# A change to a kernel

A Trainium2 kernel in raw Bass. Each change is traced through the code before it is run; then its result is given, and at the end why.

## The inputs

From the reference program:

~~~python
D_MODEL = 1024
BATCH = 1
SEQ = 512
DEPTH = 2
D_MLSTM = D_MODEL
N_MLSTM_HEADS = 4
MLSTM_HEAD_DIM = D_MLSTM // N_MLSTM_HEADS
D_CONV = D_MODEL
N_CONV_GROUPS = 8
D_MIX = D_MLSTM + D_CONV
D_IN_PROJ = 2 * D_MLSTM + 2 * D_CONV
MLSTM_CONV_K = 4
CONFORMER_CONV_K = 31
CHUNK = 128
D_FF = 4 * D_MODEL
N_ADA = 6
EPS = 1e-6
DEPTH_2 = 1
HEAD_DIM = 64
A_HEADS = 8
A_KV_HEADS = 2
IDX_HEADS = 8
IDX_DIM = 64
TOPK_MAX = 256
B_HEADS = 8
B_KV_HEADS = 2
WINDOW = 128
Q_BLOCK = 128
D_FF_2 = 4 * D_MODEL
ROPE_THETA = 10000.0
RMS_EPS = 1e-6
LN_EPS = 1e-6
A_Q = A_HEADS * HEAD_DIM
A_KV = A_KV_HEADS * HEAD_DIM
IDX_Q = IDX_HEADS * IDX_DIM
B_Q = B_HEADS * HEAD_DIM
B_KV = B_KV_HEADS * HEAD_DIM
SPLIT_SIZES = (A_Q, A_KV, A_KV, IDX_Q, IDX_DIM, IDX_HEADS, B_Q, B_KV, B_KV, D_MODEL, D_MODEL)
D_IN = sum(SPLIT_SIZES)
_drawn_inputs = setup_inputs
def setup_inputs(seed=0):
    out = dict(first_inputs(seed))
    for name, value in second_inputs(seed + 1).items():
        if name != "x":
            out[name + "_2"] = value
    return out
def setup_inputs(seed=0):
    import zlib
    import numpy as np
    out = dict(_drawn_inputs(seed))
    spreads = {}
    factors = {'b_conv_m': 4.332,
     'g_mh': 3.299,
     'b_dw': 3.629,
     'b_cn': 6.398,
     'attn_norm_w_2': 5.682,
     'idx_k_norm_w_2': 8.0,
     'idx_k_norm_b_2': 8.0,
     'sinks_2': 33.28,
     'mlp_norm_w_2': 3.331,
     'final_norm_w_2': 8.011}
    for name, (base, spread) in spreads.items():
        noise = np.random.default_rng([zlib.crc32(name.encode()), seed]).standard_normal(out[name].shape)
        drawn = base * np.exp(spread * noise) if base else spread * noise
        out[name] = __import__('jax').numpy.asarray(drawn.astype(out[name].dtype))
    for name, factor in factors.items():
        out[name] = (out[name] * factor).astype(out[name].dtype)
    return out
~~~

## The kernel

This version passes the check below. Parts that the changes do not touch are left out, as marked.

~~~python
from contextlib import ExitStack
import numpy as np
import concourse.bass as bass
from concourse import mybir
ALU = mybir.AluOpType
ACT = mybir.ActivationFunctionType
F32 = mybir.dt.float32
F32R = mybir.dt.float32r
P = 128
T = 512
D = 1024
NT = D // P
# ... lines 13 to 28 left out
I_GLU, I_XM, I_V, I_Q, I_K, I_GATE, I_Z, I_OUT, I_FF = 0, 16, 24, 26, 28, 30, 32, 40, 56
# ... lines 30 to 36 left out
V_BADA, V_GPREM, V_GPOSTM, V_GPREF, V_GPOSTF, V_BCM, V_GMH, V_BDW, V_GCN, V_BCN = 0, 48, 56, 64, 72, 80, 88, 96, 104, 112
V_WCM, V_WDW = 128, 160
PARAM_DMAS = 15
class Signal:
    def __init__(self, sem, layer=0, group=0):
        self.sem, self.layer, self.group = sem, layer, group
# ... lines 43 to 52 left out
class Steps:
    def __init__(self, eng, sem):
        self.eng, self.sem, self.n, self.loops, self.began = eng, sem, 0, [], []
    def did(self, instruction):
        instruction.then_inc(self.sem, 1)
        self.n += 1
        return self.n
    def wait(self, n=None):
        v = self.n if n is None else n
        for register, per in self.loops:
            v = register * per + v
        self.eng.wait_ge(self.sem, v)
# ... lines 65 to 67 left out
    def leave(self, times):
        _, per = self.loops.pop()
# ... lines 70 to 127 left out
LAYER = layer_plan()
# ... lines 129 to 135 left out
J_OUT = J_BRANCH + 8
J_FF = J_OUT + 8
# ... lines 138 to 167 left out
SECOND = second_plan()
USED_FIRST = 2 * RING
def program(nc, w, out):
    ctx = ExitStack()
    with ctx:
# ... lines 173 to 176 left out
        def sem(name):
            return ctx.enter_context(nc.semaphore(name))
# ... lines 179 to 200 left out
        ident = sb("ident", [P, P])
        ones = sb("ones", [P, P])
        upper = sb("upper", [P, P])
        cols = sb("cols", [P, T])
# ... lines 205 to 210 left out
        scale = sb("scale", [P, 4 * NT])
        shift = sb("shift", [P, 2 * NT])
# ... lines 213 to 225 left out
        PM = [ps(f"side{i}") for i in range(4)]
# ... lines 227 to 242 left out
        one_row = ones[0:HEADS, 0:1].to_broadcast([HEADS, T])
# ... lines 244 to 281 left out
        done = Signal(sem("product_done"), LAYER.used[-1], 2 * FF_CHUNKS)
# ... lines 283 to 290 left out
        cols_done = Signal(sem("param_columns_done"), 1)
        ada_loaded = [Signal(sem(f"ada_loaded{b}"), 0, 16 * ADA_GROUP) for b in range(2)]
        ada_used = Signal(sem("ada_used"), 0, ADA_GROUP)
# ... lines 294 to 300 stand in the diff
        x_ready = Signal(sem("x_ready"), 16)
        hv_ready = Signal(sem("h_value_ready"), 16)
        hh_ready = Signal(sem("h_high_ready"), 16)
# ... lines 304 to 396 left out
        dve_sem = sem("vector_steps")
# ... lines 398 to 406 left out
        def square(m, t):
            return tile(SH if m == 1 else SF, t)
        def wait(eng, place, signal, n):
            eng.wait_ge(signal.sem, place.value(signal, n))
# ... lines 411 to 427 left out
        def _(sp):
# ... lines 429 to 431 left out
            def load(plan, i, src, dst=None):
# ... lines 433 to 435 left out
                sp.dma_start(slot if dst is None else dst(slot), src).then_inc(loaded[chunk_slot(i)].sem, 16)
# ... lines 437 to 466 left out
            for l in range(LAYERS):
# ... lines 468 to 471 left out
                def param(dst, src):
                    sp.dma_start(dst, src).then_inc(params_loaded.sem, 16)
# ... lines 474 to 484 left out
                for p in range(4):
                    load_pair(LAYER, I_GLU + 4 * p, w_in, 0, 3 * D + p * CW)
                    load_pair(LAYER, I_GLU + 4 * p + 2, w_in, 0, 2 * D + p * CW, load_params if p == 0 else None)
                    if l == 0:
                        load_ada(l, unit_cols(ADA_FIRST + p), ADA_FIRST + p)
                for p in range(4):
                    load_pair(LAYER, I_XM + 2 * p, w_in, 0, p * CW)
                for i0, name in ((I_V, "w_v"), (I_Q, "w_q"), (I_K, "w_k")):
                    for c in range(2):
                        load(LAYER, i0 + c, w[name][l, 2 * c:2 * c + 2].rearrange("h (k p) e -> p (h k) e", p=P))
                for c, (r0, r1) in enumerate(((0, 2048), (2048, 3072))):
                    n = (r1 - r0) // T
                    load(LAYER, I_GATE + c,
                         w["w_gates"][l, r0:r1, :].rearrange("(a p h) g -> p a (h g)", p=P, h=HEADS),
                         lambda slot: gate_weights(slot, n))
                for p in range(4):
                    load_pair(LAYER, I_Z + 2 * p, w_in, 0, D + p * CW)
                def w_out(r, c):
                    return w["w_out"][l, r:r + KC * P, c:c + CW]
                for p in range(4):
                    load_pair(LAYER, I_OUT + 2 * p, w_out, D, p * CW)
                for p in range(4):
                    load_pair(LAYER, I_OUT + 8 + 2 * p, w_out, 0, p * CW)
# ... lines 508 to 511 left out
                with sp.Fori(0, FF) as g:
                    place = Place(l, g)
                    load_group(LAYER, I_FF,
# ... lines 515 to 523 left out
            for p, (col, n) in enumerate(PROJ):
                if n == CW:
                    load_pair(SECOND, 2 * p, w_in_2(n), 0, col)
                else:
                    for kh in range(2):
                        load(SECOND, 2 * p + kh, rows_of(w_in_2(n)(kh * KC * P, col)), lambda slot: slot[:, :, 0:n])
# ... lines 530 to 540 left out
            for p in range(4):
                for b, name in enumerate(("w_branch_a_2", "w_branch_b_2")):
                    load(SECOND, J_BRANCH + 2 * p + b, rows_of(w[name][0, :, p * CW:(p + 1) * CW]))
            for p in range(4):
                load_pair(SECOND, J_OUT + 2 * p, lambda r, c: w["w_out_2"][0, r:r + KC * P, c:c + CW], 0, p * CW)
            with sp.Fori(0, FF) as g:
                place = Place(LAYERS, g)
                load_group(SECOND, J_FF,
# ... lines 549 to 557 left out
        def _(pool):
            pool.memset(ones[:], 1.0).then_inc(pool_sem, 1)
            pool.memset(ident[:], 0.0).then_inc(pool_sem, 1)
# ... lines 561 to 565 left out
            pool.affine_select(out=ident[:], in_=ident[:], compare_op=ALU.not_equal, fill=1.0, base=0,
# ... lines 567 to 576 left out
            def low_part(place, plan, i):
                if i in plan.plain:
                    return
                n = plan.width.get(i, CW)
                s = chunk_slot(i)
# ... lines 582 to 592 stand in the diff
                    self.added = 0
                def add(self, place, n):
                    for u in range(self.added, min(self.added + n, TAPS)):
                        t = SHARED + u % SHARES
# ... lines 597 to 599 left out
                            wait(pool, place, tap_used, u + 1 - SHARES)
                        wait(pool, place, tap_ready, u + 1)
                        pool.tensor_tensor(tile(SC, t), tile(SC, t), tap[u % 4], ALU.add).then_inc(tap_used.sem, 1)
                    self.added = min(self.added + n, TAPS)
# ... lines 604 to 610 stand in the diff
                taps.add(place, 12)
                for i in range(I_Z, I_OUT + AHEAD):
                    low_part(place, LAYER, i)
                    taps.add(place, 4)
                for hd in range(HEADS):
                    low_part(place, LAYER, I_OUT + AHEAD + hd)
                    wait(pool, place, sqn_ready, 2 * hd + 2)
                    pool.tensor_tensor(head_square(2 * hd), head_square(2 * hd), head_square(2 * hd + 1),
# ... lines 619 to 644 stand in the diff
            def high_part(place, plan, i):
                if i in plan.plain:
                    return
# ... lines 648 to 651 left out
            class Ahead:
                def __init__(self, plan, made):
                    self.plan, self.made = plan, made
                def of(self, place, i, last=None):
                    upto = i + AHEAD + 1
                    if last is not None:
# ... lines 658 to 664 left out
            def deviation(place, sums, n, signal):
                act.activation(root[:, 0:sums.shape[1]], sums, ACT.Sqrt, bias=eps_col,
                               scale=1.0 / n).then_inc(signal.sem, 1)
            def norm_stats(place, m, src, ready):
                for t in range(NT):
                    ready(t)
                    act.activation(square(m, t), src(t), ACT.Square).then_inc(sq_ready.sem, 1)
# ... lines 672 to 674 left out
            def split_high(place, n, move=None):
                for t in range(NT):
                    wait(act, place, hv_ready, 8 * n + t + 1)
                    if move is not None:
# ... lines 679 to 682 left out
            def mlp_group(place, plan, ahead, i0, o0, sums=None, last=None):
# ... lines 684 to 692 left out
                if sums is None:
# ... lines 694 to 706 left out
            class Taps:
                def __init__(self):
                    self.made = 0
                def first(self, place):
                    for t in range(SHARED, NT):
                        wait_taken(act, place, o_glua(t))
                        act.activation(tile(SC, t), gated(t, 0, T), ACT.Identity, bias=cols[:, V_BDW + t:V_BDW + t + 1],
                                       scale=cols[:, V_WDW + t:V_WDW + t + 1]).then_inc(tap_first.sem, 1)
                def make(self, place, n):
                    for u in range(self.made, min(self.made + n, TAPS)):
# ... lines 717 to 720 left out
                        act.activation(tap[u % 4], gated(t, k, T), ACT.Identity,
                                       scale=cols[:, at:at + 1]).then_inc(tap_ready.sem, 1)
# ... lines 723 to 726 left out
            for i in range(AHEAD):
                high_part(Place(), LAYER, i)
            for l in range(LAYERS):
                place = Place(l)
                ahead = Ahead(LAYER, AHEAD)
                norm_stats(place, 0, lambda t: X[:, t, :], lambda t: wait(act, place, x_ready, t + 1))
                split_high(place, 0, lambda t: shift[:, t:t + 1])
                for p in range(4):
                    for t in (2 * p, 2 * p + 1):
                        ahead.of(place, I_GLU + 4 * p + t % 2)
                        wait_done(act, place, LAYER, o_glub(t))
# ... lines 738 to 740 left out
                def silu_short(t):
                    wait(act, place, c4_ready, t + 1)
                    act.activation(tile(SF, t), tile(SF, t), ACT.Silu,
                                   bias=cols[:, V_BCM + t:V_BCM + t + 1]).then_inc(xc_ready.sem, 1)
                taps = Taps()
                wait(act, place, ada_summed, 1 + (ADA_GLU if l == 0 else 2 * ADA_UNITS))
                for t in range(NT):
                    o = O_XM + t
                    ahead.of(place, I_XM + t)
                    wait_done(act, place, LAYER, o)
# ... lines 751 to 757 left out
                for hd in range(HEADS):
                    for t in (2 * hd, 2 * hd + 1):
# ... lines 760 to 763 left out
                        wait_done(act, place, LAYER, o)
# ... lines 765 to 770 left out
                for t in range(NT):
                    o = O_Q + t
                    ahead.of(place, I_Q + t // 4)
                    wait_done(act, place, LAYER, o)
                    act.activation(tile(SH, t), bank(o)[:], ACT.Copy).then_inc(taken[o % 4].sem, 1)
                    taps.make(place, 1)
                for hd in range(HEADS):
                    ahead.of(place, I_K + hd // 2)
                    wait_done(act, place, LAYER, O_K + 2 * hd + 1)
# ... lines 780 to 801 left out
                for t in range(NT):
                    o = O_Z + t
                    ahead.of(place, I_Z + t)
                    wait_done(act, place, LAYER, o)
# ... lines 806 to 830 left out
                def conv_share(t):
                    o = o_outa(t)
                    wait_done(act, place, LAYER, o)
# ... lines 834 to 839 left out
                act.activation(em_cols, em_cols, ACT.Exp, scale=-1.0).then_inc(em_ready.sem, 1)
# ... lines 841 to 845 left out
                for t in range(NT):
                    wait(act, place, cy_ready, t + 1)
                    act.activation(tile(SC, t), tile(SC, t), ACT.Silu, scale=cols[:, V_GCN + t:V_GCN + t + 1],
                                   bias=cols[:, V_BCN + t:V_BCN + t + 1]).then_inc(ca_ready.sem, 1)
# ... lines 850 to 899 left out
            def swap(src, dst, signal, quadrants=4):
                for q in range(quadrants):
                    p0, p1 = q * 32, (q ^ 1) * 32
                    act.activation(dst[p0:p0 + 32, :], src[p1:p1 + 32, :], ACT.Copy).then_inc(signal.sem, 1)
            def rope(r):
                o = ROPED[r]
                ahead.of(place, 2 * PAIR_OF[o])
                wait_done(act, place, SECOND, o)
# ... lines 908 to 912 left out
            wait_done(act, place, SECOND, U_IK)
# ... lines 914 to 923 left out
            act.activation(ik_rstd, ik_rstd, ACT.Exp, scale=-0.5).then_inc(ik_rstd_ready.sem, 1)
# ... lines 925 to 927 left out
            def token_values(k, o):
                ahead.of(place, 2 * PAIR_OF[o])
                wait_done(act, place, SECOND, o)
# ... lines 931 to 943 left out
            for t in range(2 * NT):
                o = U_GA + t
                ahead.of(place, 2 * PAIR_OF[o])
                wait_done(act, place, SECOND, o)
# ... lines 948 to 1008 left out
        def _(dve):
            steps = Steps(dve, dve_sem)
            pending = []
            def ada_take():
                while pending:
                    place, k, dst = pending.pop()
# ... lines 1015 to 1041 left out
            def refine(sums, n, count, signal):
# ... lines 1043 to 1051 left out
                dve.scalar_tensor_tensor(y, q, 1.5, y, ALU.add, ALU.mult).then_inc(signal.sem, 1)
# ... lines 1053 to 1057 left out
            def normalise(place, m, n, gain, move):
# ... lines 1059 to 1062 left out
                def low(t):
                    wait(dve, place, hh_ready, 8 * n + t + 1)
                    dve.scalar_tensor_tensor(tile_r(SB_, t), va[:, t % 2, :], move(t), tile_r(SA, t).bitcast(F32),
                                             ALU.add, ALU.subtract).then_inc(hs_ready.sem, 1)
# ... lines 1067 to 1073 left out
            def residual(place, m, x0, slot, gain):
                token_rstd(place, m)
                for t in range(0, NT, 2):
# ... lines 1077 to 1080 left out
                    for u in (t, t + 1):
                        steps.wait(steps.n - 1 + u - t)
                        dve.scalar_tensor_tensor(X[:, u, :], PB[u % 4][:], gain(u), X[:, u, :],
                                                 ALU.mult, ALU.add).then_inc(x_ready.sem, 1)
            def mlp_group(place, plan, o0, k0, between=None, dst=lambda t: tile(SE, t)):
# ... lines 1086 to 1098 left out
                for t in range(NT):
                    if between is not None and t % 2 == 0:
# ... lines 1101 to 1103 left out
                    dve.tensor_tensor(dst(t), bank(o)[:], dst(t), ALU.add).then_inc(taken[o % 4].sem, 1)
            def clear_y(place):
                steps.did(dve.memset(region_f[:, SE:SE + SLOT], 0.0))
            def conv_pair(place, t0, taps, weight, src, dst, bias, signal, begin=0, end=None):
                end = taps if end is None else end
                steps.wait()
                for k in range(begin, end):
                    for t in (t0, t0 + 1):
                        wk = cols[:, weight + k * NT + t:weight + k * NT + t + 1]
                        running = PM[2 + t % 2][:]
                        sum_in = tile(dst, t) if k == begin else running
                        sum_out = tile(dst, t) if k == end - 1 else running
                        if k == 0:
                            ins = dve.tensor_scalar(sum_out, src(t, k, T), wk, bias(t), ALU.mult, ALU.add)
                        else:
                            if k > begin:
                                steps.wait(steps.n - 1 if k < taps - 1 or t == t0 else steps.n)
                            ins = dve.scalar_tensor_tensor(sum_out, src(t, k, T), wk, sum_in, ALU.mult, ALU.add)
# ... lines 1122 to 1127 left out
            def long_conv(place, t0, begin=0, end=CONV_C):
                conv_pair(place, t0, CONV_C, V_WDW, gated, SC, lambda t: cols[:, V_BDW + t:V_BDW + t + 1], cv_ready,
# ... lines 1130 to 1142 left out
            for l in range(LAYERS):
                place = Place(l)
                md = mod[l]
                wait(dve, place, cols_done, 1)
                steps.did(dve.tensor_copy(cols[:, 0:V_BCN + NT], PM[0][:, 0:V_BCN + NT]))
                steps.did(dve.tensor_copy(cols[:, V_WCM:V_WDW + CONV_C * NT], PM[0][:, V_WCM:V_WDW + CONV_C * NT]))
                steps.wait()
                steps.did(dve.tensor_tensor(md[:, 0:16], md[:, 0:16], cols[:, V_BADA:V_BADA + 16], ALU.add))
                steps.wait()
# ... lines 1152 to 1157 stand in the diff
                steps.did(dve.memset(region_f[:, SE:SF].rearrange("p (t c) -> p t c", t=NT)[:, :, 0:CONV_M - 1], 0.0))
                def modulation(k, slot=SG):
                    if l == 0:
                        ada_unit(place, k, md[:, 4 * k:4 * k + 4], slot)
                def glu(p):
                    for t in (2 * p, 2 * p + 1):
                        o = o_glua(t)
                        wait_taken(dve, place, o_glub(t))
                        wait_done(dve, place, LAYER, o)
# ... lines 1167 to 1174 left out
                                          ALU.subtract).then_inc(xms_ready.sem, 1)
                def xc_low(*tiles):
                    for t in tiles:
# ... lines 1178 to 1183 stand in the diff
                modulation(5)
                long_conv(place, 0, 0, 14)
                glu(1)
                modulation(6)
                long_conv(place, 0, 14, 29)
                glu(2)
                modulation(7)
                long_conv(place, 0, 29)
# ... lines 1192 to 1197 stand in the diff
                if l:
                    long_conv(place, 2, 20, 24)
                short_conv(place, 2)
# ... lines 1201 to 1212 left out
                dve.tensor_scalar(gt, PM[0][0:8, :], bgate, None, ALU.add).then_inc(gates_biased.sem, 1)
# ... lines 1214 to 1217 left out
                steps.did(dve.tensor_tensor_scan(gb, one_row, glf, 0.0, ALU.mult, ALU.add))
# ... lines 1219 to 1224 left out
                steps.did(dve.tensor_tensor(m_row, gb, negM, ALU.add))
# ... lines 1226 to 1228 left out
                for t in range(NT):
                    wait(dve, place, cmean, t + 1)
                    dve.scalar_tensor_tensor(tile(SC, t), PM[t % 2][:], -1.0 / P, tile(SC, t), ALU.mult,
                                             ALU.add).then_inc(cxc_ready.sem, 1)
                def diagonal(h):
                    wait(dve, place, bc_done, h + 1)
                    for j in range(BLK):
                        a_col = a_cols[:, j * HEADS + h:j * HEADS + h + 1]
                        dve.scalar_tensor_tensor(dg[j], PM[0][:, j * P:(j + 1) * P], a_col, upper[:],
                                                 ALU.add, ALU.add).then_inc(dg_ready.sem, 1)
# ... lines 1239 to 1264 left out
                def centred(h):
                    wait(dve, place, hm_mean, h + 1)
                    wait(dve, place, ho_ready, 2 * h + 2)
                    for t in (2 * h, 2 * h + 1):
                        dve.scalar_tensor_tensor(tile(SG, t), PM[1][:], -1.0 / (2 * P), tile(SG, t), ALU.mult,
                                                 ALU.add).then_inc(xcn_ready.sem, 1)
                def head_gate(h):
                    for t in (2 * h, 2 * h + 1):
                        wait(dve, place, sqn_ready, t + 1)
                        dve.scalar_tensor_tensor(tile(SG, t), tile(SG, t), cols[:, V_GMH + t:V_GMH + t + 1],
# ... lines 1275 to 1323 left out
                        head_low(t - 1)
                head_low(NT - 1)
                for t in range(NT):
# ... lines 1327 to 1350 stand in the diff
                    steps.enter(g, per_group)
                    inner = Place(l, g)
                    def between(n):
# ... lines 1354 to 1357 left out
                    mlp_group(inner, LAYER, O_FF, 0, between if l == 0 else None)
                    steps.leave(FF)
                residual(place, 3, 16, SE, lambda t: scale[:, 3 * NT + t:3 * NT + t + 1])
            place = Place(LAYERS)
            dve.wait_ge(cols_2.sem, 1)
            steps.did(dve.tensor_copy(cols[:, 0:3 * NT], PM[0][:, 0:3 * NT]))
            steps.did(dve.tensor_scalar(neg_sink, PM[0][:, 3 * NT:4 * NT], -1.0, None, ALU.mult))
            steps.wait()
            def normalise_2(m, n, gain):
                token_rstd(place, m)
                def value(t):
                    dve.scalar_tensor_tensor(va[:, t % 2, :], X[:, t, :], cols[:, gain + t:gain + t + 1], rb,
# ... lines 1370 to 1381 left out
            def rope(r, dst):
# ... lines 1383 to 1391 left out
                for to, p0, p1 in dst:
                    dve.tensor_tensor(to, v[p0:p1, :], s[p0:p1, :], ALU.add).then_inc(roped.sem, 1)
# ... lines 1394 to 1405 left out
            dve.scalar_tensor_tensor(ik_c, PM[1][0:HD, :], -1.0 / HD, ik_raw[0:HD, :], ALU.mult,
                                     ALU.add).then_inc(ik_centred.sem, 1)
# ... lines 1408 to 1412 left out
            dve.tensor_scalar(ik_c, ik_c, idx_gain, idx_move, ALU.mult, ALU.add).then_inc(ik_normed.sem, 1)
# ... lines 1414 to 1417 left out
            for e in range(2):
                dve.tensor_tensor(IKD[e * HD:(e + 1) * HD, :], ik_c, ik_tmp, ALU.add).then_inc(ik_ready.sem, 1)
# ... lines 1420 to 1457 left out
            def logits(u):
# ... lines 1459 to 1470 left out
                dve.tensor_tensor_reduce(LG[u % 4][:, 0:n], PM[u % 2][:, 0:n], mask, -1.0 / 8, first,
                                         ALU.add, ALU.min, neg_max(u)).then_inc(logit_ready.sem, 1)
# ... lines 1473 to 1478 left out
            def block_out(wd):
# ... lines 1480 to 1492 left out
                dve.tensor_tensor(OSB[wd % 2].rearrange("p (h d) -> p h d", h=8),
                                  bank(o)[:].rearrange("p (h d) -> p h d", h=8),
                                  recip.unsqueeze(2).to_broadcast([P, 8, HD]), ALU.mult).then_inc(taken[o % 4].sem, 1)
# ... lines 1496 to 1517 left out
            for t in range(NT + 1):
                if t < NT:
# ... lines 1520 to 1523 left out
                    wait_done(dve, place, SECOND, ya)
                    dve.tensor_tensor(va[:, t % 2, :], bank(ya)[:], tile(SF, t), ALU.mult).then_inc(taken[ya % 4].sem, 1)
                    wait_done(dve, place, SECOND, yb)
# ... lines 1527 to 1529 left out
                    dve.tensor_tensor(va[:, t % 2, :], va[:, t % 2, :], sqt[:, t % 2, :], ALU.add).then_inc(mix_value.sem, 1)
# ... lines 1531 to 1534 left out
            for t in range(NT):
                o = U_OUT + t
                wait_done(dve, place, SECOND, o)
                dve.tensor_tensor(X[:, t, :], bank(o)[:], X[:, t, :], ALU.add).then_inc(taken[o % 4].sem, 1)
            normalise_2(1, 1, NT)
            with dve.Fori(0, FF - 1) as g:
                steps.enter(g, 0)
                mlp_group(Place(LAYERS, g), SECOND, U_FF, 0, dst=lambda t: X[:, t, :])
                steps.leave(FF - 1)
            mlp_group(Place(LAYERS, FF - 1), SECOND, U_FF, 0, dst=lambda t: X[:, t, :])
# ... lines 1545 to 1550 left out
            for t in range(NT):
                dve.scalar_tensor_tensor(tile(SE, t), X[:, t, :], cols[:, 2 * NT + t:2 * NT + t + 1], rb,
# ... lines 1553 to 1557 left out
        def _(pe):
# ... lines 1559 to 1562 left out
            def use_chunk(place, plan, i, jobs, need=None, width=P):
                wait(pe, place, low_ready, plan.split(i))
                s = chunk_slot(i)
                for o, parts, start, stop in jobs:
                    if start:
                        wait_bank(pe, place, o)
                    for n, (kk, c, (hs, ls), k) in enumerate(parts):
                        if need is not None:
# ... lines 1571 to 1583 left out
            class Need:
                def __init__(self, waiting):
                    self.waiting, self.seen = waiting, set()
                def __call__(self, k):
                    if k not in self.seen:
                        self.seen.add(k)
                        self.waiting(k)
            def token_sums(sums, squares, start, stop):
                for s in range(BLK):
                    ins = pe.matmul(sums[:, s:s + 1], squares[:, s * P:(s + 1) * P], ones[:, 0:1],
                                    start=start and s == 0, stop=stop and s == BLK - 1)
                return ins
            def spread(dst, columns):
                for s in range(BLK):
# ... lines 1598 to 1613 stand in the diff
                    ins = pe.matmul(PM[1][:, c:c + 1], ada_acc[:, c * P:(c + 1) * P], ones[:, 0:1], start=True, stop=True)
                ins.then_inc(ada_cols.sem, 1)
            def mlp_group(place, plan, i0, o0, k0, between=None):
                h = Need(lambda k: wait(pe, place, hs_ready, 8 + k + 1))
# ... lines 1618 to 1620 left out
                for p in range(4):
                    use_pair(place, plan, i0 + 8 + 2 * p, o0 + NT + 2 * p, (SC, SD), f)
                    if between is not None:
# ... lines 1624 to 1626 left out
            pe.transpose(PM[0][:, 0:NT], c_rows, ident[0:NT, 0:NT]).then_inc(c_cols.sem, 1)
            for t in range(NT):
                if t >= 4:
                    pe.wait_ge(x_ready.sem, t - 3)
                for s in range(BLK):
                    ins = pe.transpose(PB[t % 4][:, s * P:(s + 1) * P], x_rows[:, s, t * P:(t + 1) * P], ident[:])
# ... lines 1633 to 1635 left out
            for l in range(LAYERS):
                place = Place(l)
                wait(pe, place, params_loaded, 16 * PARAM_DMAS)
                settled(pe)
# ... lines 1640 to 1646 stand in the diff
                    use_pair(place, LAYER, I_GLU + 4 * p + 2, o_glua(2 * p), (SA, SB_), h)
                    if l == 0:
                        ada_columns(place, ADA_FIRST + p)
                for p in range(4):
                    use_pair(place, LAYER, I_XM + 2 * p, O_XM + 2 * p, (SA, SB_), h)
                for i0, o0, ready, slots in ((I_V, O_V, xms_ready, (SG, SH)), (I_Q, O_Q, xcs_ready, (SG, SF)),
                                             (I_K, O_K, xcs_ready, (SG, SF))):
                    x = Need(lambda k: wait(pe, place, ready, k + 1))
                    for c in range(2):
                        use_chunk(place, LAYER, i0 + c,
# ... lines 1657 to 1659 left out
                def value_transposes(j):
# ... lines 1661 to 1664 left out
                    for q in range(4):
                        ins = pe.transpose(bank(O_VT + j)[:, q * P:(q + 1) * P],
                                           xm(4 * (j % 2) + q, CONV_M - 1 + j // 2 * P, P), ident[:])
                    ins.then_inc(vtr_done.sem, 1)
                n = 0
                for i, kinds in ((I_GATE, (0, 1)), (I_GATE + 1, (2,))):
# ... lines 1671 to 1686 left out
                wait_used(pe, place, LAYER, I_GATE + 1)
                pe.sem_inc(gates_done.sem, 1)
                z = Need(lambda k: None)
                def gate_product(c):
                    use_half(place, LAYER, I_Z + c // 2 * 2, O_Z + c // 2 * 2, (SA, SB_), c % 2, z)
                def conv_mean(t):
# ... lines 1693 to 1700 left out
                    pe.matmul(PM[t % 2][:], ones[:], tile(SC, t), start=True, stop=True).then_inc(cmean.sem, 1)
                def conv_var(t):
# ... lines 1703 to 1705 left out
                    token_sums(PM[2][:, t * BLK:(t + 1) * BLK], tile(SD, t), True, True).then_inc(cvar.sem, 1)
                gate_product(0)
                wait(pe, place, gates_biased, 1)
                pe.matmul(PM[1][0:P - HEADS, :], ident[0:8, HEADS:P], gt, start=True, stop=True).then_inc(fg_done.sem, 1)
# ... lines 1710 to 1712 left out
                for s in range(BLK):
                    for n, row in enumerate((a_row, m_row)):
                        at = (n * BLK + s) * HEADS
                        ins = pe.transpose(PM[1][:, at:at + HEADS], row[:, s * P:(s + 1) * P], ident[0:HEADS, 0:HEADS])
# ... lines 1717 to 1737 left out
                def stabiliser(hd):
# ... lines 1739 to 1742 left out
                    pe.matmul(PM[0][:], ident[0:HEADS, hd:hd + 1].to_broadcast([HEADS, P]), negM,
# ... lines 1744 to 1754 left out
                def head_mean(hd):
                    wait(pe, place, ho_ready, 2 * hd + 2)
                    for e in range(2):
                        ins = pe.matmul(PM[1][:], ones[:], tile(SG, 2 * hd + e), start=e == 0, stop=e == 1)
                    ins.then_inc(hm_mean.sem, 1)
                a = Need(lambda k: wait(pe, place, cas_ready, k + 1))
                def conv_product(c):
                    if c == 0:
                        wait(pe, place, cy_ready, NT)
                    use_half(place, LAYER, I_OUT + c // 2 * 2, o_outa(c // 2 * 2), (SD, SC), c % 2, a)
# ... lines 1765 to 1769 left out
                for hd in range(HEADS):
# ... lines 1771 to 1786 left out
                    for s in range(BLK):
                        for j in range(s + 1):
                            ins = pe.matmul(PM[1][:, s:s + 1], prob[:, j, s * P:(s + 1) * P], ones[:, 0:1],
# ... lines 1790 to 1806 left out
                def head_var(hd):
                    wait(pe, place, pair_sums, hd + 1)
                    token_sums(PM[3][:, hd * BLK:(hd + 1) * BLK], head_square(2 * hd), True, True).then_inc(hm_var.sem, 1)
# ... lines 1810 to 1823 left out
                for p in range(4):
                    use_half(place, LAYER, I_OUT + 8 + 2 * p, O_OUTH + 2 * p, (SF, SG), 0, y)
                    if l == 0 and p:
                        ada_columns(place, ADA_GLU + p - 1)
# ... lines 1828 to 1847 stand in the diff
                wait_taken(pe, place, o)
                if k:
                    pe.wait_ge(vt_ready.sem, k)
                for s in range(BLK):
                    ins = pe.transpose(PM[3][:, s * P:(s + 1) * P], relu_s[k][:, s * P:(s + 1) * P], ident[:])
                ins.then_inc(vt_done.sem, 1)
            for p, (col, n) in enumerate(PROJ):
                o = FIRST_OF[p]
                if n == CW:
                    use_pair(place, SECOND, 2 * p, o, (SA, SB_), need)
                else:
                    for kh in range(2):
                        use_chunk(place, SECOND, 2 * p + kh,
                                  [(o, [(kk, 0, (SA, SB_), KC * kh + kk) for kk in range(KC)], kh == 0, kh == 1)],
                                  need, n)
                if p == 3:
                    wait_taken(pe, place, U_IK)
                    for s in range(BLK):
                        ins = pe.transpose(PM[0][:, s * IH:(s + 1) * IH], ik_raw[HD:IK, s * P:(s + 1) * P],
                                           ident[HD:IK, HD:IK])
                    ins.then_inc(iw_done.sem, 1)
                    pe.matmul(PM[1][0:HD, :], ones[0:HD, 0:HD], ik_raw[0:HD, :], start=True, stop=True).then_inc(ik_mean.sem, 1)
                if p == 4:
                    pe.wait_ge(ik_squared.sem, 1)
                    pe.matmul(PM[2][0:HD, :], ones[0:HD, 0:HD], ik_tmp, start=True, stop=True).then_inc(ik_var.sem, 1)
# ... lines 1873 to 1902 left out
            def transposes(u):
# ... lines 1904 to 1908 left out
                for s in range(unit_keys(u) // P):
                    ins = pe.transpose(PM[2 + u % 2][:, s * P:(s + 1) * P], LG[u % 4][:, s * P:(s + 1) * P], ident[:])
# ... lines 1911 to 1924 left out
            def back(wd):
# ... lines 1926 to 1928 left out
                for j in range(4):
                    ins = pe.transpose(bank(o + 1)[:, j * P:(j + 1) * P], OSB[wd % 2][:, j * P:(j + 1) * P], ident[:])
# ... lines 1931 to 1944 left out
            for p in range(4):
                for b in range(2):
                    o = U_BR + 4 * p + 2 * b
                    use_chunk(place, SECOND, J_BRANCH + 2 * p + b,
                              [(o + m, [(kk, m * P, (SA, SB_), 4 * b + kk) for kk in range(KC)], True, True)
                               for m in range(2)])
# ... lines 1951 to 1961 stand in the diff
                if t < 4:
                    wait_bank(pe, place, o)
                else:
                    pe.wait_ge(out_ready[t % 2].sem, (t - 4) // 2 + 1)
                for s in range(BLK):
                    ins = pe.transpose(bank(o)[:, s * P:(s + 1) * P], tile(SE, t)[:, s * P:(s + 1) * P], ident[:])
# ... lines 1968 to 1986 left out
~~~

## The check

Each version is built for the chip and then run in the instruction-level simulator with its race detector on. The run must end, and the outputs must be finite and agree with the reference within bounds. A version can fail by a data race, a semaphore race, a deadlock, NaN or inf, wrong values, a read of memory that it has not written, or a refusal by the build. The simulator fills memory that was never written with NaN and refuses most reads of bytes that still belong to an earlier tile.

## Change 1, to the kernel above

~~~diff
--- before.py
+++ after.py
@@ -294,7 +294,7 @@
         ada_summed = Signal(sem("ada_summed"), 0, ADA_GROUP)
         ada_cols = Signal(sem("ada_columns"), 0, ADA_GROUP)
         sq_ready = Signal(sem("square_ready"), 32)
-        sq_sums = Signal(sem("square_sums"), 2 * (NT - 2))
+        sq_sums = Signal(sem("square_sums"), 4 * (NT - 2))
         pair_sums = Signal(sem("head_square_sums"), HEADS)
         sq_summed = Signal(sem("squares_summed"), 4)
         r_ready = Signal(sem("rstd_ready"), 4)
@@ -582,11 +582,11 @@
                 wait(pool, place, high_ready, plan.split(i))
                 pool.tensor_tensor(ring_low[:, s, :, 0:n], ring_f[:, s, :, 0:n], ring_high[:, s, :, 0:n].bitcast(F32),
                                    ALU.subtract).then_inc(low_ready.sem, 1)
-            def sum_squares(place, m, chain):
+            def sum_squares(place, m):
                 for t in range(1, NT - 1):
                     wait(pool, place, sq_ready, 8 * m + t + 1)
                     if t > 1:
-                        wait(pool, place, sq_sums, (NT - 2) * chain + t - 1)
+                        wait(pool, place, sq_sums, (NT - 2) * m + t - 1)
                     pool.tensor_tensor(square(m, 0), square(m, 0), square(m, t), ALU.add).then_inc(sq_sums.sem, 1)
             class Taps:
                 def __init__(self):
@@ -604,7 +604,11 @@
             for l in range(LAYERS):
                 place = Place(l)
                 taps = Taps()
-                for i in range(I_GATE):
+                early = 2 if l else 0
+                for i in range(early):
+                    low_part(place, LAYER, i)
+                sum_squares(place, 0)
+                for i in range(early, I_GATE):
                     low_part(place, LAYER, i)
                     if i >= TAPS_FROM:
                         taps.add(place, 2 if i < I_V else 3)
@@ -619,26 +623,29 @@
                                        ALU.add).then_inc(pair_sums.sem, 1)
                 for i in range(I_OUT + AHEAD + HEADS, I_FF):
                     low_part(place, LAYER, i)
-                sum_squares(place, 1, 0)
+                sum_squares(place, 1)
+                sum_squares(place, 2)
                 with pool.Fori(0, FF) as g:
                     for i in range(I_FF, I_FF + FF_CHUNKS):
                         low_part(Place(l, g), LAYER, i)
-                sum_squares(place, 3, 1)
+                sum_squares(place, 3)
             place = Place(LAYERS)
             low_part(place, SECOND, 0)
+            low_part(place, SECOND, 1)
+            sum_squares(place, 0)
             pool.memset(mask_pair, 0.0).then_inc(pool_sem, 1)
             pool.wait_ge(pool_sem, 9)
             pool.affine_select(out=mask_own, in_=mask_own, compare_op=ALU.is_ge, fill=NEG, base=0,
                                pattern=[[-1, P]], channel_multiplier=1).then_inc(masks_ready.sem, 1)
             pool.affine_select(out=mask_before, in_=mask_before, compare_op=ALU.is_ge, fill=NEG, base=-1,
                                pattern=[[1, P]], channel_multiplier=-1).then_inc(masks_ready.sem, 1)
-            for i in range(1, J_FF):
+            for i in range(2, J_FF):
                 low_part(place, SECOND, i)
-            sum_squares(place, 1, 0)
+            sum_squares(place, 1)
             with pool.Fori(0, FF) as g:
                 for i in range(J_FF, J_FF + FF_CHUNKS):
                     low_part(Place(LAYERS, g), SECOND, i)
-            sum_squares(place, 2, 1)
+            sum_squares(place, 2)
         @block.scalar
         def _(act):
             steps = Steps(act, act_sem)
@@ -1152,6 +1159,19 @@
                 steps.did(dve.scalar_tensor_tensor(scale[:, 0:NT], md[:, 8:16], 1.0, cols[:, V_GPREM:V_GPREM + NT],
                                                    ALU.add, ALU.mult))
                 steps.did(dve.tensor_copy(shift[:, 0:NT], md[:, 0:NT]))
+                def add_bias(a, b):
+                    steps.wait()
+                    steps.did(dve.tensor_tensor(md[:, a:b], md[:, a:b], cols[:, V_BADA + a:V_BADA + b], ALU.add))
+                    steps.wait()
+                def gate_gain(dst, m, g):
+                    steps.did(dve.tensor_tensor(scale[:, dst * NT:(dst + 1) * NT], md[:, m * NT:(m + 1) * NT],
+                                                cols[:, g:g + NT], ALU.mult))
+                def post_mixer():
+                    gate_gain(1, 2, V_GPOSTM)
+                    steps.did(dve.tensor_copy(shift[:, NT:2 * NT], md[:, 3 * NT:4 * NT]))
+                def pre_hidden():
+                    steps.did(dve.scalar_tensor_tensor(scale[:, 2 * NT:3 * NT], md[:, 4 * NT:5 * NT], 1.0,
+                                                       cols[:, V_GPREF:V_GPREF + NT], ALU.add, ALU.mult))
                 steps.wait()
                 normalise(place, 0, 0, lambda t: scale[:, t:t + 1], lambda t: shift[:, t:t + 1])
                 steps.did(dve.memset(region_f[:, SD:SE].rearrange("p (t c) -> p t c", t=NT)[:, :, 0:CONV_C - 1], 0.0))
@@ -1178,6 +1198,11 @@
                         wait(dve, place, xch_ready, t + 1)
                         dve.tensor_tensor(tile_r(SF, t), tile(SF, t), tile_r(SG, t).bitcast(F32),
                                           ALU.subtract).then_inc(xcs_ready.sem, 1)
+                if l:
+                    add_bias(16, 48)
+                    post_mixer()
+                    pre_hidden()
+                    gate_gain(3, 5, V_GPOSTF)
                 late = 14 if l == 0 else 24
                 modulation(4)
                 glu(0)
@@ -1192,6 +1217,9 @@
                 long_conv(place, 2, 0, 14)
                 glu(3)
                 ada_take()
+                if l == 0:
+                    add_bias(16, 32)
+                    post_mixer()
                 if l:
                     long_conv(place, 2, 14, 20)
                 short_conv(place, 0)
@@ -1327,24 +1355,21 @@
                     o = O_OUTH + t
                     if t % 2 == 0:
                         modulation(ADA_GLU + t // 2, SB_)
+                    if l == 0 and t == 5:
+                        add_bias(32, 40)
+                        pre_hidden()
                     wait_taken(dve, place, o_outa(t))
                     wait_done(dve, place, LAYER, o)
                     dve.tensor_tensor(tile(SA, t), bank(o)[:], tile(SA, t), ALU.add).then_inc(taken[o % 4].sem, 1)
                 ada_take()
-                steps.wait()
-                steps.did(dve.tensor_tensor(md[:, 16:48], md[:, 16:48], cols[:, V_BADA + 16:V_BADA + 48], ALU.add))
-                steps.wait()
-                for dst, m, g in ((1, 2, V_GPOSTM), (3, 5, V_GPOSTF)):
-                    steps.did(dve.tensor_tensor(scale[:, dst * NT:(dst + 1) * NT], md[:, m * NT:(m + 1) * NT],
-                                                cols[:, g:g + NT], ALU.mult))
-                steps.did(dve.scalar_tensor_tensor(scale[:, 2 * NT:3 * NT], md[:, 4 * NT:5 * NT], 1.0,
-                                                   cols[:, V_GPREF:V_GPREF + NT], ALU.add, ALU.mult))
-                steps.did(dve.tensor_copy(shift[:, NT:2 * NT], md[:, 3 * NT:4 * NT]))
                 for t in range(NT):
                     wait_taken(dve, place, O_OUTH + t)
                 steps.wait()
                 residual(place, 1, 8, SA, lambda t: scale[:, NT + t:NT + t + 1])
                 normalise(place, 2, 1, lambda t: scale[:, 2 * NT + t:2 * NT + t + 1], lambda t: shift[:, NT + t:NT + t + 1])
+                if l == 0:
+                    add_bias(40, 48)
+                    gate_gain(3, 5, V_GPOSTF)
                 clear_y(place)
                 with dve.Fori(0, FF) as g:
                     per_group = DVE_GROUP if l == 0 else 0
@@ -1598,16 +1623,29 @@
                     ins = pe.matmul(dst[:, s * P:(s + 1) * P], columns[:, s:s + 1].to_broadcast([P, P]), ident[:],
                                     start=True, stop=True)
                 return ins
-            def norm_sums(place, m, chain=None):
-                if chain is not None:
-                    wait(pe, place, sq_sums, (NT - 2) * (chain + 1))
+            def keep_busy(side, n):
+                for _ in range(n):
+                    pe.matmul(side[:], ident[:], ones[:, 0:1].to_broadcast([P, T]), start=True, stop=True)
+            def norm_sums(place, m, updates=False, busy=(0, 0)):
+                side = PM[1] if updates else PM[0]
+                if updates:
+                    for t in range(NT - 1):
+                        wait(pe, place, sq_ready, 8 * m + t + 1)
+                        keep_busy(side, 1)
+                    wait(pe, place, sq_ready, 8 * m + NT)
+                    token_sums(PM[3], square(m, NT - 1), True, False)
+                    wait(pe, place, sq_sums, (NT - 2) * (m + 1))
+                    ins = token_sums(PM[3], square(m, 0), False, True)
+                else:
+                    wait(pe, place, sq_sums, (NT - 2) * (m + 1))
                     token_sums(PM[3], square(m, 0), True, False)
-                for t in range(NT) if chain is None else (NT - 1,):
-                    wait(pe, place, sq_ready, 8 * m + t + 1)
-                    ins = token_sums(PM[3], square(m, t), t == 0, t == NT - 1)
+                    wait(pe, place, sq_ready, 8 * m + NT)
+                    ins = token_sums(PM[3], square(m, NT - 1), False, True)
                 ins.then_inc(sq_summed.sem, 1)
+                keep_busy(side, busy[0])
                 wait(pe, place, r_small, m + 1)
                 spread(PM[2], inv_cols[:, 0:BLK]).then_inc(r_ready.sem, 1)
+                keep_busy(side, busy[1])
             def ada_columns(place, k):
                 wait(pe, place, ada_summed, k + 2)
                 for c in range(4):
@@ -1640,7 +1678,10 @@
                 for r, n in ((0, V_BCN + NT), (1, P), (2, P), (3, (CONV_C - 28) * NT)):
                     ins = pe.transpose(PM[0][:, r * P:r * P + n], rows[0:n, r, :], ident[0:n, 0:n])
                 ins.then_inc(cols_done.sem, 1)
-                norm_sums(place, 0)
+                if l == 0:
+                    norm_sums(place, 0)
+                else:
+                    norm_sums(place, 0, True, (2, 3))
                 h = Need(lambda k: wait(pe, place, hs_ready, k + 1))
                 for p in range(4):
                     use_pair(place, LAYER, I_GLU + 4 * p, o_glub(2 * p), (SA, SB_), h)
@@ -1828,20 +1869,20 @@
                     use_half(place, LAYER, I_OUT + 8 + 2 * p, O_OUTH + 2 * p, (SF, SG), 1, y)
                 if l == 0:
                     ada_columns(place, ADA_GLU + 3)
-                norm_sums(place, 1, 0)
-                norm_sums(place, 2)
+                norm_sums(place, 1, busy=(2, 0))
+                norm_sums(place, 2, True, (2, 3))
                 with pe.Fori(0, FF) as g:
                     inner = Place(l, g)
                     def between(p):
                         if p < ADA_GROUP:
                             ada_columns(inner, ADA_UNITS + p)
                     mlp_group(inner, LAYER, I_FF, O_FF, 0, between if l == 0 else None)
-                norm_sums(place, 3, 1)
+                norm_sums(place, 3, busy=(2, 0))
             place = Place(LAYERS)
             pe.wait_ge(params_2.sem, 16 * 6)
             pe.transpose(PM[0][:, 0:3 * NT], rows_2, ident[0:3 * NT, 0:3 * NT])
             pe.matmul(PM[0][:, 3 * NT:4 * NT], ones[0:1, :], sink_row, start=True, stop=True).then_inc(cols_2.sem, 1)
-            norm_sums(place, 0)
+            norm_sums(place, 0, True, (2, 3))
             need = Need(lambda k: wait(pe, place, hs_ready, k + 1))
             def values(k):
                 o = (U_AV, U_BV)[k]
@@ -1951,11 +1992,11 @@
             mixed = Need(lambda k: pe.wait_ge(mix_split.sem, k + 1))
             for p in range(4):
                 use_pair(place, SECOND, J_OUT + 2 * p, U_OUT + 2 * p, (SC, SD), mixed)
-            norm_sums(place, 1, 0)
+            norm_sums(place, 1, busy=(2, 3))
             with pe.Fori(0, FF - 1) as g:
                 mlp_group(Place(LAYERS, g), SECOND, J_FF, U_FF, 0)
             mlp_group(Place(LAYERS, FF - 1), SECOND, J_FF, U_FF, 0)
-            norm_sums(place, 2, 1)
+            norm_sums(place, 2, busy=(2, 2))
             for t in range(NT):
                 o = U_LAST + t
                 pe.wait_ge(final_ready.sem, t + 1)
~~~

### Trace

1. The diff, hunk by hunk:
   - `sq_sums` goes from 12 to `4 * (NT - 2)` = 24 per layer.
   - Pool `sum_squares(place, m)` takes its base from `m`. Tiles are SF, or SH for m = 1.
   - Pool layer start adds `early` (0 or 2) low parts and then `sum_squares(place, 0)`.
   - Pool layer end adds sums for m = 2. SECOND runs chunks 0 and 1, then sum 0, then the masks.
   - DVE adds helpers on `md`, `scale` and `shift`.
   - DVE at layer 1 runs all the bias work early. Layer 0 runs it in three parts: after `glu(3)`, at t == 5, and after `normalise(place, 2, ...)`.
   - PE adds `keep_busy` on PM[0] or PM[1] and a new `norm_sums` on PM[3] and PM[2]. The call sites change to match.

2. Counts of `sq_sums`. Each call adds for t = 1..6, which is 6 increments. A layer calls m = 0, 1, 2, 3, so it makes 24, equal to the new constant. Pool at t = 2 waits for 6m+1 and at t = 6 for 6m+5. PE waits for 6(m+1). At layer 1, m = 2, the base is 24 and PE waits for 42, which are the increments 37..42 of that call. At `Place(LAYERS)` the base is 48 and the waits are 54, 60 and 66, with sums m = 0, 1, 2 issued in that order. PE has four `norm_sums` per layer and three in SECOND, one for each. The counts close.

3. Are all eight squares summed once? Pool adds tiles 1..6 into tile 0, and PE adds tile 0 and tile 7. In the plain branch tile 0 uses start True and tile 7 stop True. In the `updates` branch tile 7 goes first with `True, False`, then tile 0 with `False, True`. In `token_sums` only s == 0 carries start. It clears the bank's bits, and columns 1..3 then find clear bits and overwrite. The second call adds. This matches the Trainium skill, PSUM page, on `first_mm` over a 2 KiB zero region. `keep_busy` matmuls go to another bank, so they clear nothing in PM[3].

4. Could tile 0 or tiles 1..6 be overwritten while Pool still reads them? PE increments `sq_summed` and `r_ready` only after waiting for 6(m+1). The normalisation that follows depends on these, so a later writer of SF behind it is behind Pool too. Pool at t = 1 waits for `sq_ready` 8m+2, which covers squares 0 and 1. Between adds into tile 0 it waits on its own semaphore, which the GPSIMD page calls for only across cores and which orders the adds in any case. Closed.

5. Does the new Pool order make a cycle? At layer 0, `sum_squares(place, 0)` comes first. The Scalar engine makes its AHEAD high parts and then the squares, gated by `x_ready`. PE transposes feed X, and no printed line there needs a low part. PE reaches `use_pair` only after its `norm_sums`, so low part 0 is not needed earlier. No cycle.

6. At layer 1 Pool first runs low parts 0 and 1, which need `high_ready` for chunk 1 before the squares. `Ahead(LAYER, AHEAD)` says that AHEAD chunks are already made at layer entry. Is AHEAD at least 2? Its definition and the end of `of` are left out. With AHEAD = 1 and chunk 1 not plain, chunk 1's high part would wait for `ahead.of(place, I_GLU + ...)`, which comes after the squares and `split_high`, and Pool would stall. The printed lines bound AHEAD from below only at 1: `rope` calls `ahead.of(place, 2 * PAIR_OF[o])` and then waits for both chunks of a pair. The literal 2 beside it suggests two chunks, but this stays a residual doubt, and the same holds for SECOND chunk 1.

7. At the layer end, sums 1 and 2 run before the FF low parts. All low parts below I_FF are issued before, so the output product can finish. PE's FF group comes after `norm_sums(place, 2, ...)`. No cycle.

8. Is PM[0] free for `keep_busy` at m = 1 and m = 3? The visible readers at m = 1 are DVE `diagonal` and the gate bias. The squares of the mixer output follow those through the head outputs and `y`. The first busy matmul stands after the wait for all eight squares. At m = 3 the parameter columns were copied at the layer start. PE's next transposes to PM[0] follow on the same queue, and the tensor engine page has matmuls complete in program order. In SECOND, m = 1 and m = 2 come after the logits of PM[u % 2], because X is updated from their results. Closed.

9. Is PM[1] free in the `updates` branch? At m = 2 of layer 0 the last reader is DVE's `ada_take` of unit 11. The first busy matmul waits for `sq_ready` 16+1. That square needs `x_ready` from `residual`, issued after `ada_take()` and the `steps.wait()` behind it. At m = 1 that argument would fail, since the squares of SA may precede `ada_take`; there the side is PM[0], because `updates` is False. At layer 1 and SECOND, m = 0, DVE may be copying the parameter columns from PM[0]; there the side is PM[1]. For layer 1 the FF units are taken in the groups before `residual(place, 3, ...)`; the lines of `between` are left out. Each choice holds.

10. The trailing busy matmuls carry no increment. Later visible readers of PM[1] wait on a later PE increment (`ada_cols`, `hm_mean`, `ik_mean`), and in-order completion covers the busy writes. DVE itself writes nothing into PM[1]; `conv_pair` writes PM[2] and PM[3]. The operands are fp32 `ident` and a zero-step `ones` column of 512 elements into one full bank: 512 × 4 = 2048 bytes, legal.

11. DVE values at layer 0. Units write `md[:, 4k:4k+4]`. After `glu(3)` and `ada_take()`, units 4..7 are in, so columns 16..31 are complete. `add_bias(16, 32)` and `post_mixer` read 16..23 and 24..31. The old code added the same bias once.

12. At t == 5, are columns 32..39 there? The modulation calls at t = 0, 2, 4 are units 8, 9, 10 if ADA_GLU is 8. The Scalar engine waits for `ada_summed` 1 + ADA_GLU, and PE's last early unit is ADA_FIRST + 3 with wait k + 2, which fits 7 and 9. Unit 9 must have been taken by the call for unit 10. `ada_unit` is left out, but PM[1] columns 0..3 are reused by every unit, and PE's only printed wait before rewriting them is `ada_summed`. So taking unit 9 before unit 10 is summed is what keeps the passing code free of a race. Then `pre_hidden` reads 32..39 complete. Unit 11 is taken by the final `ada_take()`, and `add_bias(40, 48)` with `gate_gain(3, 5, ...)` follows. All 32 columns get the bias once.

13. At layer 1 `modulation` does nothing, and `mod[1]` was filled in layer 0's FF loop, as its first 16 columns already require. `add_bias(16, 48)` and all gains run there; the layer 0 branches are skipped. Nothing doubles.

14. Could an early write to `scale` or `shift` hit an old reader? `shift[:, NT:2 * NT]` may be read on the Scalar engine by the move of norm 2 in layer 0. DVE waited for that norm's `hh_ready` long before layer 1. `scale[:, 3 * NT:]` is read by `residual(place, 3, ...)`. DVE has since waited for `hh_ready` of layer 1, which depends on its `x_ready`. New writes are covered by a later `steps.wait`: `conv_pair` opens with one, and the one before `residual(place, 1, ...)` follows the t == 5 work. `gate_gain(3, ...)` after norm 2 lies ahead of the FF loop and the step waits in `residual`. Step numbers are computed in Python, and the loop count per group is untouched.

15. Weighing: no certain fault appears. The riskiest new access is the busy write to PM[1] at m = 2 against `ada_take`, closed by the wait on `sq_ready` behind `residual`. The main doubt is the unseen AHEAD for low part 1, which would show as a hang. The forecast is that the version passes.

Verdict before the run: it passes the check (chance of passing: 85 in 100).

### Result

The version passed the check. It also gave the right result on a Trainium2 chip.

## Why change 1 passed

A near version failed with a data race:

~~~text
PsumBankConflict: PSUM bank conflict (core 0): PE WRITE(side1) and the earlier DVE READ(side1) both use PSUM bank 5, partitions 0-31, and nothing orders them: the earlier instruction is DVE instruction #524 and engine PE is only synchronized with DVE instructions through #523.
Prior Instruction I-6030 : DVE TensorCopy out=[dt.float32@mod0_set+44:[[48, 128], [1, 4]]] in=[dt.float32@side1_set:[[512, 128], [1, 4]]]  update:S[vector_steps]++1
[cut]
~~~

From that version to this one:

~~~diff
--- before.py
+++ after.py
@@ -1624,12 +1624,13 @@
                                     start=True, stop=True)
                 return ins
-            def keep_busy(n):
+            def keep_busy(side, n):
                 for _ in range(n):
-                    pe.matmul(PM[1][:], ident[:], ones[:, 0:1].to_broadcast([P, T]), start=True, stop=True)
+                    pe.matmul(side[:], ident[:], ones[:, 0:1].to_broadcast([P, T]), start=True, stop=True)
             def norm_sums(place, m, updates=False, busy=(0, 0)):
+                side = PM[1] if updates else PM[0]
                 if updates:
                     for t in range(NT - 1):
                         wait(pe, place, sq_ready, 8 * m + t + 1)
-                        keep_busy(1)
+                        keep_busy(side, 1)
                     wait(pe, place, sq_ready, 8 * m + NT)
                     token_sums(PM[3], square(m, NT - 1), True, False)
@@ -1642,8 +1643,8 @@
                     ins = token_sums(PM[3], square(m, NT - 1), False, True)
                 ins.then_inc(sq_summed.sem, 1)
-                keep_busy(busy[0])
+                keep_busy(side, busy[0])
                 wait(pe, place, r_small, m + 1)
                 spread(PM[2], inv_cols[:, 0:BLK]).then_inc(r_ready.sem, 1)
-                keep_busy(busy[1])
+                keep_busy(side, busy[1])
             def ada_columns(place, k):
                 wait(pe, place, ada_summed, k + 2)
~~~

The tightest place is the busy matmuls of `norm_sums(place, 1, busy=(2, 0))` in layer 0. Before them, `ada_columns(place, ADA_GLU + 3)` writes unit 11 into PM[1], and DVE copies it out in the `ada_take()` after the SA adds. PE waits only for `sq_sums` and `sq_ready` there. The last square follows the last add into SA, and that add stands before `ada_take()` in DVE's program. These waits order nothing against the copy.

`side = PM[1] if updates else PM[0]` keeps it right: this call has `updates` False, so it writes PM[0], whose visible DVE readers come earlier. At m = 2 the side is PM[1], but the first busy matmul waits for a square of X that `residual` wrote, after `ada_take()` and `steps.wait()`.

The near version's `keep_busy` always wrote `PM[1]`. Its message names a DVE TensorCopy from side1 to mod0+44. Columns 44..47 are unit 11. PE was synchronized through #523, and the copy is #524. #523 is likely the last SA add. The printed part of the message names no PE instruction id, but the repair changes only the bank of the `keep_busy` matmuls, and the m = 1 ones are those that no printed wait orders behind this copy. The deciding rule, two engines on one PSUM bank and quadrant must be ordered, comes from the message and the PSUM page.

The trace in hindsight. The forecast was right. Step 9 decided it: it says that at m = 1 "the squares of SA may precede `ada_take`", which is the near version's race, and that PM[0] is used there. Step 8 is false in "The visible readers at m = 1 are DVE `diagonal` and the gate bias": the centring loop over `PM[t % 2][:]` also reads PM[0] for t = 0, 2, 4, 6, and so do the two parameter copies at the layer start. All are earlier in DVE's program than the SA adds, so its conclusion stands. Step 10's list "(`ada_cols`, `hm_mean`, `ik_mean`)" is incomplete in the same way: the centring loop reads PM[1] for odd t behind `cmean`, and `logits` reads `PM[u % 2]`. The `cmean` increment is a later PE one too, and the logits come after the `ik_mean` product on PE's queue, so that conclusion also stands.

The counts recompute: 24 per layer, and waits of 54, 60 and 66 in the second part. Step 6 rested on the left-out AHEAD; the pass settles that no hang follows. Steps 9, 12 and 13 leaned on left-out lines of `between` and `ada_unit`.

To carry over. When filler matmuls that write a PSUM bank are added to keep TensorE busy, check at each call site that the last reader of that bank is ordered before them by a wait that PE already makes, and choose the bank per call site.
